# A change to a kernel

A Trainium2 kernel in raw Bass. Each change is traced through the code before it is run; then its result is given, and at the end why.

## The inputs

From the reference program:

~~~python
D_MODEL = 1024
BATCH = 1
SEQ = 512
DEPTH = 2
HEAD_DIM = 64
ROPE_DIMS = HEAD_DIM // 4
ROPE_THETA = 500000.0
Q_BLOCK = 128
CONV_W = 3
CONV_WIDTH = 512
DIFF_HEADS = 4
DIFF_V_DIM = 2 * HEAD_DIM
NSA_HEADS = 8
NSA_GROUPS = 2
NSA_HPG = NSA_HEADS // NSA_GROUPS
CMP_BLOCK = 32
CMP_STRIDE = 16
SEL_BLOCK = 64
SEL_TOPK = 16
N_LOCAL_SEL = 2
WINDOW = 512
PHI_HIDDEN = 128
BRANCH_WIDTH = 512
N_BRANCHES = 3
D_FF = 2816
ALPHA = (2 * DEPTH) ** 0.25
BETA = (8 * DEPTH) ** -0.25
LN_EPS = 1e-5
NEG = -1e30
BIG = 1e30
COL_SIZES = (CONV_WIDTH, CONV_WIDTH, CONV_WIDTH,
             DIFF_HEADS * 2 * HEAD_DIM, DIFF_HEADS * 2 * HEAD_DIM, DIFF_HEADS * DIFF_V_DIM,
             NSA_HEADS * HEAD_DIM, 6 * NSA_GROUPS * HEAD_DIM, N_BRANCHES * NSA_HEADS,
             N_BRANCHES * D_MODEL)
D_IN = sum(COL_SIZES)
SPLIT_POINTS = tuple(int(c) for c in np.cumsum(COL_SIZES)[:-1])
N_MIXERS = 2
N_A_LAYERS = (DEPTH + 1) // 2
N_B_LAYERS = DEPTH // 2
RMS_EPS = 1e-6
def setup_inputs(seed=0):
    out = dict(first_inputs(seed))
    for name, value in second_inputs(seed + 1).items():
        if name != "x":
            out[name + "_2"] = value
    return out
def setup_inputs(seed=0):
    import zlib
    import numpy as np
    out = dict(_drawn_inputs(seed))
    spreads = {}
    factors = {'diff_lambda': 2.957,
     'diff_subln': 6.569,
     'ffn_conv_b': 3.234,
     'a_gate_b_2': 8.0,
     'b_w1_2': 8.0,
     'b_w2_2': 8.0,
     'b_a0_2': 3.055,
     'b_a1_2': 3.023,
     'b_a2_2': 3.154,
     'b_gn_b_2': 8.0,
     'nsa_cmp_pos': 4.416,
     'a_conv_b_2': 3.256,
     'a_b_out_2': 3.48}
    for name, (base, spread) in spreads.items():
        noise = np.random.default_rng([zlib.crc32(name.encode()), seed]).standard_normal(out[name].shape)
        drawn = base * np.exp(spread * noise) if base else spread * noise
        out[name] = __import__('jax').numpy.asarray(drawn.astype(out[name].dtype))
    for name, factor in factors.items():
        out[name] = (out[name] * factor).astype(out[name].dtype)
    return out
~~~

## The kernel

This version passes the check below. Parts that the changes do not touch are left out, as marked.

~~~python
import concourse.bass as bass
from concourse import mybir
from concourse.alu_op_type import AluOpType as ALU
from contextlib import ExitStack
import math
import numpy as np
F32 = mybir.dt.float32
F32R = mybir.dt.float32r
ACT = mybir.ActivationFunctionType
AXX = mybir.AxisListType.X
P = 128
S = 512
D = 1024
KT = D // P
ST = S // P
DEPTH = 2
# ... lines 17 to 24 left out
FT = DFF // P
ALPHA = (2 * DEPTH) ** 0.25
# ... lines 27 to 29 left out
RING = 4
CHUNK = 8 * P
C_Z, C_DV, C_VSG, C_PHI, C_MERGE, C_WO, C_UP, C_DOWN = 28, 4, 4, 4, 36, 8, 2 * FT, 24
# ... lines 33 to 37 left out
B_MERGE = B_DV + C_DV - 1
B_WO = B_MERGE + C_MERGE
B_UP = B_WO + C_WO
B_DOWN = B_UP + C_UP
CPL = B_DOWN + C_DOWN
# ... lines 43 to 60 left out
for _name, _n in (("ident", P), ("lane", P), ("maskneg", P), ("mean", P), ("cmask", ST * NCMP),
# ... lines 62 to 79 left out
SUB = 32
# ... lines 81 to 112 left out
for _name, _n in (("ln", 2 * 6 * KT), ("mem_norm", KT), ("conv_w", 4 * KT), ("conv_b", KT), ("b_in", 2 * KT),
# ... lines 114 to 152 left out
def build(nc, a, out, stop=None):
    ctx = ExitStack()
    with ctx:
# ... lines 156 to 159 left out
        ps = ctx.enter_context(nc.psum_tensor("ps", [P, 8, 512], F32))
# ... lines 161 to 171 left out
        X, XL = over("X", 0, KT), over("X_lo", 0, KT, F32R)
        AH = over("source_hi", 8, KT, F32R)
        XH, XHF = AH, AH.bitcast(F32)
# ... lines 175 to 190 left out
        RS = sb("RS", [P, S])
        G0 = tiles(over("G0_a", 68, 5), over("G0_b", 53, 3))
        GATES = G0 + tiles(over("G1_a", 64, 4), over("G1_b", 32, 4), over("G2_a", 48, 4), over("G2_b", 40, 2), over("G2_c", 52, 1)) + [RS[:]]
# ... lines 194 to 223 left out
        def cst(name):
            c, n = CCOL[name]
            return CST[:, c:c + n]
# ... lines 227 to 230 left out
        used = sem("used")
# ... lines 232 to 245 left out
        cs_tr = sem("cs_tr")
        cs_pt = sem("cs_pt")
        cs_av = sem("cs_av")
        cs_out = sem("cs_out")
        lam_step = sem("lam_step")
        at_sc = sem("at_sc")
        at_max = sem("at_max")
        at_exp = sem("at_exp")
        at_comb = sem("at_comb")
        at_tr = sem("at_tr")
        at_pta, at_ptd = sem("at_pta"), sem("at_ptd")
        at_av = sem("at_av")
        at_out = sem("at_out")
        yb_step = sem("yb_step")
        ytr = sem("ytr")
        y_hi, y_lo = sem("y_hi"), sem("y_lo")
        const_r = sem("const_r")
        w_hi, w_lo = sem("w_hi"), sem("w_lo")
        sg = sem("sg")
        kv_swap = sem("kv_swap")
        mg = sem("mg")
        x1pre = sem("x1pre")
        x2pre = sem("x2pre")
        x1 = sem("x1")
        up_a = sem("up_a")
        up_c = sem("up_c")
# ... lines 272 to 279 stand in the diff
        JUNK = sb("JUNK", [P, 1])
        PAR2 = sb("PAR2", [P, NPAR2])
        LRU = sb("LRU", [P, 4, KT])
        lane0 = CCOL["lane"][0]
        MID = CST[:, lane0:lane0 + 3 * KT * NC].rearrange("p (a n c) -> p a n c", a=3, n=KT)
        MN = MEMT.rearrange("p t n -> p (t n)").rearrange("p (k s) -> p k s", k=KT)
        CST2 = CST2T.rearrange("p t n -> p (t n)")
        MK = Z[:, 8:12, :].rearrange("p k s -> p (k s)").rearrange("p (k s) -> p k s", k=KT)
        MV = Z[:, 12:16, :].rearrange("p k s -> p (k s)").rearrange("p (k n) -> p k n", k=2)
        MNH, MNL = [t.rearrange("p t n -> p (t n)").rearrange("p (k s) -> p k s", k=KT) for t in (MEM_HI, MEM_LO)]
        MNHF = MNH.bitcast(F32)
        MP = T[:, 0:4, :].rearrange("p k s -> p (k s)").rearrange("p (u h s) -> p u h s", u=2, h=MH)
        SPARE = RHF[:].rearrange("p j (e s) -> p (j e) s", e=2)
        VSGF = VSG[:].rearrange("p t n -> p (t n)")
        CSF = CS[:].rearrange("p t h n -> p (t h n)")
        cos0 = CCOL["cos"][0]
        MIX = [[T[:, n, :] for n in range(KT)], [SPARE[:, n, :] for n in range(KT)]]
        TW, TA_, TG = Y[0:HD, 8, :], Y[HD:P, 8, :], Y[:, 10, :]
        AR = over("AR", 8, 2 * KT).rearrange("p (a n) s -> p a n s", a=2)
        TURNING = [t.rearrange("p n s -> p (n s)").rearrange("p (l i c x) -> p l i c x", l=2, i=2, c=NC)
                   for t in (Y[:, 0:KT, :], Z[:, 8:16, :], Z[:, 16:24, :], YL[:, 0:KT, :])]
        BH, KH, VH, OUT_LOW = [[t[:, n // QU, n % 2, :, n % QU // 2 * CH:n % QU // 2 * CH + CH] for n in range(KT)] for t in TURNING]
        def by_chunk(x):
            return x.rearrange("p (c t) -> p c t", c=NC)
        def four_heads(x):
            return x.rearrange("p (b i) t -> p b i t", b=2)
# ... lines 306 to 316 left out
        PU = RS[:].rearrange("p (a q i) -> p a q i", a=2, q=QU)
# ... lines 318 to 320 left out
        TMP = [RS[:], over("TMP", 72, 1)[:, 0, :]]
# ... lines 322 to 361 left out
        OUT_AT = {i: at for at, i in enumerate((2, 4, 6, 8, 10, 12))}
        IN_AT = {i: at for at, i in enumerate((0, 3, 5, 9, 11))}
# ... lines 364 to 391 left out
        kk = {k: sem(f"kk_{k}") for k in ("sum", "root", "cast", "done")}
# ... lines 393 to 403 left out
        def _(sp):
            for j in range(RING):
                sp.dma_start(ring[:, j, :], a["weights"][j]).then_inc(landed[j], 16)
                if j < 2:
                    for h in (2 * j, 2 * j + 1):
                        two = slice(2 * h, 2 * h + 2)
                        sp.dma_start(X[:, two, :], a["x"][:, two, :]).then_inc(x_in[h], 16)
            sp.dma_start(CST[:], a["cst"]).then_inc(cst_in, 16)
# ... lines 412 to 426 left out
            for n in range(0, KT, 2):
                sp.wait_ge(xr2, 6 * KT + n // 2 + 1)
                sp.wait_ge(in_add, len(IN_AT) + n // 2 + 1)
                sp.dma_start(out[:, n:n + 2, :], X[:, n:n + 2, :]).then_inc(out_done, 16)
            sp.wait_ge(out_done, KT // 2 * 16)
        @block.tensor
        def _(pe):
# ... lines 434 to 440 left out
            def warm(bank, n, t=CST):
                for _ in range(n):
                    mm(ps[:, bank, :], cst("mean"), t[:, 0:S], start=True, stop=True)
# ... lines 444 to 451 left out
            def first_quad(split, bank, hi, lo, ready, base, step=1, banks_free=None, lanes=RING - 1, before=None, skewed=False, late=None):
                def step_of(k, j):
                    pe.wait_ge(ready, base + step * (k + 1))
# ... lines 455 to 468 left out
                        step_of(2, j)
                    for k in range(3):
                        step_of(k, 2)
                for k in range(3 if skewed else 0, KT):
                    if before is not None and k == before[0]:
                        before[1]()
                    for j in range(lanes):
                        step_of(k, j)
                for j in range(lanes, RING):
                    if banks_free is not None:
                        pe.wait_ge(banks_free[0], banks_free[1] + (j + 1))
                    product(split + j, j, bank + j, hi, lo)
            def product(split, j, bank, hi, lo, between={}):
                pe.wait_ge(w_lo, split + 1)
                for k in range(KT):
                    if k in between:
                        between[k]()
                    ins = three(ps[:, bank, :], wh(j, k), wl(j, k), tile(hi, k), tile(lo, k), k == 0, k == KT - 1)
                ins.then_inc(used, 1)
            def tokens(split, j, part, n, bank=0):
                pe.wait_ge(w_lo, split + 1)
                for t in range(ST):
                    for e in range(2):
                        k, c = 2 * part + e, slice(t * P, t * P + P)
                        ins = three(ps[:, bank + t, 0:n], XH[:, k, c], XL[:, k, c], RH[:, j, e * 512:e * 512 + n],
# ... lines 494 to 500 stand in the diff
                    ins = mm(ps[b * 32:b * 32 + 32, bank, 0:P], cst("mean")[:, 0:32], src[:, b * P:b * P + P], start=start, stop=stop)
                return ins
            def from_block(bank):
                for b in range(ST):
                    row = cst("ident")[:, b * 32:b * 32 + 1].to_broadcast([P, P])
                    ins = mm(ps[:, bank, b * P:b * P + P], row, RS[:, 0:P], start=True, stop=True)
                return ins
            def sums(l, i):
                at = l * 2 + i
                pe.wait_ge(ln["dve"], at * LN_DVE + LN_SUM)
                mm(ps[:, 4, :], cst("mean"), RS[:], start=True, stop=False)
                by_block(7, RS[:], True, False)
                pe.wait_ge(ln["qadd"], at * (KT - 3) + KT - 3)
                by_block(5, QSUM, True, False)
            def sums_of(l, i, n):
                at, last = l * 2 + i, n == KT - 1
                pe.wait_ge(ln["xc"], at * KT + n + 1)
# ... lines 518 to 528 stand in the diff
            def scores(l, u):
                kind, qi, which = UNITS[u]
                W = (qi + 1) * P
                if u > 0:
                    pe.wait_ge(at_exp, 2 * (l * NU + u))
                for m in ((0, 1, 2, 3) if kind == "diff" else (0, 2, 1, 3)):
                    if kind == "diff":
                        h, o = 2 * which + m // 2, (m % 2) * HD
                        q, k = Z[o:o + HD, Z_DQ + h, qi * P:W], Z[o:o + HD, Z_DK + h, 0:W]
                    else:
                        o, r = (m // 2) * HD, 2 * which + m % 2
                        q, k = Z[o:o + HD, Z_NQ + r, qi * P:W], Z[o:o + HD, Z_KS + kind, 0:W]
                    mm(ps[:, m, 0:W], q, k, start=True, stop=False)
                for m in range(4):
                    ins = mm(ps[:, m, qi * P:W], MASK[:, 0:P], MASK[:, P:2 * P], start=False, stop=True)
                ins.then_inc(at_sc, 1)
            def copied(at):
                pe.wait_ge(at_pta if at[0] == "act" else at_ptd, at[1])
            def turn(l, u, i):
                kind, qi, which = UNITS[u]
                pe.wait_ge(at_comb, half_done(l, u, i))
                if i < 2 and U_CS <= u < U_SEL:
                    pe.wait_ge(cs_pt, l * ST + u - U_CS + 1)
                elif copy_before(l, u, i) is not None:
                    copied(copy_before(l, u, i))
                m = 2 * i if kind == "diff" else i
                for kb in range(qi + 1):
                    ins = nc.tensor.transpose(ps[:, 4 + i % 2, kb * P:kb * P + P],
                                              PROB[:, (u % 2) * 4 + m, kb * P:kb * P + P], cst("ident"))
# ... lines 558 to 582 left out
            for l in range(DEPTH):
                Q = l * (CPL // RING)
                W0 = l * SPL
                if l == 0:
                    pe.wait_ge(zeros, 1)
                    for _ in range(4):
                        mm(ps[:, 7, :], RS[:, 0:P], RS[:], start=True, stop=True)
                first_quad(W0, 0, XH, XL, x_ready, l * 16, 2, (zc, l * C_Z), 1 if l == 0 else RING - 1)
                with pe.Fori(1, Z_DQ // RING) as i:
                    for j in range(RING):
                        pe.wait_ge(zc, l * C_Z + i * RING + (j + 1))
                        product(W0 + i * RING + j, j, j, XH, XL)
                pe.wait_ge(cst_in, 16)
                pe.wait_ge(const_r, 1)
                for q in range(Z_DQ // RING, C_Z // RING):
                    for j in range(RING):
                        pe.wait_ge(zc, l * C_Z + q * RING + (j + 1))
                        product(W0 + q * RING + j, j, j, XH, XL)
# ... lines 601 to 607 left out
                for c in range(C_PHI):
                    kv, j = c // 2, (B_PHI + c) % RING
                    arrived(Q + (B_PHI + c) // RING, j)
# ... lines 611 to 618 left out
                for kv in range(2):
                    ins = nc.tensor.transpose(ps[:, 6, kv * NB:kv * NB + NB], HB[:, kv, :], cst("ident")[0:NB, 0:NB])
# ... lines 621 to 639 left out
                def turn_cs(u, qi):
# ... lines 641 to 643 left out
                    for h in range(NH):
                        ins = nc.tensor.transpose(ps[0:NCMP, 4 + h // 4, (h % 4) * P:(h % 4) * P + P], CS[:, qi, h, :], cst("ident"))
# ... lines 646 to 652 left out
                for u in range(NU):
# ... lines 654 to 667 left out
                    product(W0 + (n_split(B_MERGE) + u), u % RING, 7, XH, XL, between)
                    values(l, u)
                def turn_diff():
# ... lines 671 to 673 left out
                    for c in range(4):
                        for t in range(ST):
                            ins = nc.tensor.transpose(ps[:, 4 + c, t * P:t * P + P], YB[:, t, c, :], cst("ident"))
# ... lines 677 to 694 left out
                first_quad(W0 + n_split(B_WO), 0, MR, ML, y_lo, l * Y_N + 12, 1, (mg, l * 24 + 24), skewed=True)
                shift(l, 0)
                for j in range(RING):
                    pe.wait_ge(x1pre, l * RING + RING + (j + 1))
                    product(W0 + (n_split(B_WO) + RING + j), j, j, MR, ML)
                sums(l, 0)
# ... lines 701 to 706 left out
                with pe.Fori(1, C_UP // RING) as i:
                    for j in range(RING):
                        pe.wait_ge(up_c, l * C_UP + i * RING + (j + 1))
                        product(W0 + i * RING + (n_split(B_UP) + j), j, j, XH, XL)
                for i in range(2):
                    if i == 1:
                        shift(l, 1)
                    for n in range(4):
                        pe.wait_ge(up_c, l * C_UP + C_UP + n + 1)
                        pe.wait_ge(x2pre, l * RING + (i * RING + n + 1))
                        last = i == 1 and n == RING - 1
                        if last:
                            sums(l, 1)
                        for c in range(3):
                            f = 3 * n + c
                            pe.wait_ge(up_h, l * FT + min(8 * c + 8, FT) + 2)
                            pe.wait_ge(w_lo, W0 + (i * 12 + n_split(B_DOWN) + f + 1))
                            for k in range(8 * c, min(8 * c + 8, FT)):
                                if last and k == FT - 2:
# ... lines 726 to 741 left out
            def mem_squares():
                pe.wait_ge(scaled, 4 + KT)
                pe.wait_ge(mem_y, 1)
                mm(ps[:, 5, 0:S2], cst("mean"), MSUM, start=True, stop=True)
                for t in range(2):
                    ins = mm(ps[:, 5, S2 + t:S2 + t + 1], MSUM[:, t * P:t * P + P], cst("mean")[:, 0:1], start=True, stop=True)
# ... lines 748 to 753 left out
            def gemm(first, tiles, hi, lo, free, base, src, bank=0, event=None, before=None, skewed=False, second=None, third=None, lanes=RING - 1, late=None):
                done = 0
                if src is not None:
                    first_quad(n_split(first), bank, hi, lo, src_lo, src, 1, (free, base), lanes, before, skewed, late)
                    done = 1
                if second is not None:
                    second()
                if event is not None:
                    other = (bank + RING) % 8
                    for j in range(RING):
                        if j == 1:
                            pe.wait_ge(in_add, IN_AT[event] + 1)
                            mm(ps[:, other + 3, :], cst("mean"), SQX[:, 0, :], start=True, stop=True).then_inc(rms_var, 1)
                        if j == 3:
                            pe.wait_ge(rms_std, event + 1)
                        product(n_split(first) + RING + j, j, other + j, hi, lo)
                    done = 2
                    if tiles > 2 * RING:
                        for j in range(RING):
                            pe.wait_ge(free, base + RING + j + 1)
                            product(n_split(first) + 2 * RING + j, j, bank + j, hi, lo)
                        done = 3
                if third is not None:
                    third()
                if tiles > done * RING:
                    with pe.Fori(done, tiles // RING) as i:
                        for j in range(RING):
                            pe.wait_ge(free, i * RING + (base + j + 1))
                            product(i * RING + (n_split(first) + j), j, bank + j, hi, lo)
            def tail(l):
# ... lines 784 to 814 left out
                def turned2(qi):
                    pe.wait_ge(m_p, l * ST + qi + 1)
                    for kb in range(2):
                        if 1 <= qi < ST - 1:
                            pe.wait_ge(m_pt, l * 2 * ST + 2 * (qi - 1) + kb + 1)
                        for h in range(MH):
                            ins = nc.tensor.transpose(ps[:, MEM_TURNED[qi] + kb, h * P:h * P + P],
                                                      MP[:, qi % 2, h, kb * P:kb * P + P], cst("ident"))
# ... lines 823 to 893 left out
            for c in range(C_MK):
                if c == 1:
                    rms_spread(6)
                if c == 4:
                    for n in range(KT):
                        pe.wait_ge(rms_sq, 7 * KT + n + 1)
                        ins = mm(ps[:, 0, :], cst("mean"), SQX[:, n, :], start=(n == 0), stop=(n == KT - 1))
# ... lines 901 to 916 left out
            def head_cast(bank, n):
                for b in range(ST):
                    for e in range(2):
                        own = b * 32 + 2 * n + e
                        ins = mm(ps[e * HD:e * HD + HD, bank, b * P:b * P + P], cst("ident")[:, own:own + 1].to_broadcast([P, HD]), ROWS,
# ... lines 922 to 986 left out
            def kk_cast(n):
                if n >= 2:
                    pe.wait_ge(kk["done"], n - 1)
# ... lines 990 to 1052 left out
            def turn_tokens(u):
                B, n0, t, c = unit(u)
                for i in range(QU // 2):
                    x = slice(i * P, i * P + P)
                    for src, dst in zip(TURNING, (TOK_BK[:, 0, x], TOK_BK[:, 1, x], TOK_V[:, x])):
                        ins = nc.tensor.transpose(dst, src[:, u % 2, i, c, :], cst("ident"))
# ... lines 1059 to 1134 left out
            def turn_output(u):
                pe.wait_ge(rw["yn"], u + 1)
                TURNED = turned_at(u)[0]
                for i in range(QU // 2):
                    ins = nc.tensor.transpose(TURNED[:, i::QU // 2, :], YTOK[u % 2][:, 2 * i:2 * i + 2, :].rearrange("p e x -> p (e x)"), cst("ident"))
# ... lines 1140 to 1188 left out
        def _(act):
# ... lines 1190 to 1193 left out
            def ahead(quad, j, end=None):
                if end is None or quad * RING + j + 3 < end:
                    round_chunk(quad + (j + 3) // RING, (j + 3) % RING)
# ... lines 1197 to 1202 left out
            def squared(l, i, n):
                at = l * 2 + i
                if n == KT - 3:
                    av(JUNK[:], cst("eps"), ACT.Sqrt)
                act.wait_ge(ln["xc"], at * KT + n + 1)
                if n >= 2:
                    act.wait_ge(ln["qadd"], at * (KT - 3) + max(1, n - 2))
                av(SQ[n % 2], X[:, n, :], ACT.Square).then_inc(ln["act"], 1)
            def layer_norm(l, i, bias, following):
                s, at = ln, l * 2 + i
                slot = following * RING - 1
                act.wait_ge(s["sums"], at * LN_SUMS + LN_MEAN)
                av(SQ[KT % 2][:, 0:P], ps[:, 7, 0:P], ACT.Square).then_inc(s["act"], 1)
                ahead(slot // RING, slot % RING)
                act.wait_ge(s["dve"], at * LN_DVE + LN_VAR)
                av(RS[:, 0:P], QSUM[:, 0:P], ACT.Sqrt, bias=cst("eps")).then_inc(s["act"], 1)
                last_slot(following)
                if at == 2 * DEPTH - 1:
                    act.wait_ge(par2_in, 16)
                    for n in range(KT):
                        act.wait_ge(s["y"], at * KT + n + 1)
                        av(X[:, n, :], X[:, n, :], ACT.Identity, bias=par(bias, n, 1)).then_inc(xr2, 1)
                        if n >= 1:
                            av(SQX[:, n - 1, :], X[:, n - 1, :], ACT.Square).then_inc(rms_sq, 1)
                        act.wait_ge(xr2, n + 1)
                        av(AH[:, n, :], X[:, n, :], ACT.Copy, scale=par2("ln", n, 1)).then_inc(src_hi, 1)
                    av(SQX[:, KT - 1, :], X[:, KT - 1, :], ACT.Square).then_inc(rms_sq, 1)
                else:
                    for n in range(KT):
                        act.wait_ge(s["y"], at * KT + n + 1)
                        av(XH[:, n, :], X[:, n, :], ACT.Identity, bias=par(bias, n, 1)).then_inc(s["hi"], 1)
            act.sem_inc(zc, 4)
            act.sem_inc(mg, 4)
            act.sem_inc(x1pre, 4)
            act.sem_inc(x2pre, 4)
            act.sem_inc(up_c, 4)
            act.sem_inc(up_h, 2)
            for free in (scaled, t_ready, mup_r, rkv):
                act.sem_inc(free, 4)
            for j in range(RING - 1):
                round_chunk(0, j)
                if j < 2:
                    for n in range(j * KT // 2, (j + 1) * KT // 2):
                        if n % 2 == 0:
                            act.wait_ge(x_in[n // 2], 16)
                        av(XH[:, n, :], X[:, n, :], ACT.Copy).then_inc(src_hi, 1)
            last_slot(0)
            act.wait_ge(cst_in, 16)
            for l in range(DEPTH):
                C, Q = l * CPL, l * (CPL // RING)
                act.wait_ge(x_ready, l * 16 + 16)
                act.dma_start(PAR[:], a["par"][l]).then_inc(par_in, 16)
                for j in range(RING):
                    act.wait_ge(used, C + j + 1)
                    if j:
                        ahead(Q, j)
# ... lines 1259 to 1274 left out
                with act.Fori(1, Z_DQ // RING) as i:
                    for j in range(RING):
                        act.wait_ge(used, C + i * RING + (j + 1))
                        ahead(Q + i, j)
                        av(Z[:, bass.ds(i * RING + j, 1), :], ps[:, j:j + 1, :], ACT.Copy).then_inc(zc, 1)
                for g in range(len(ROPE_GROUPS)):
                    q, first = Z_DQ // RING + g, ROPE_GROUPS[g][0]
                    for j in range(RING):
                        act.wait_ge(used, C + q * RING + (j + 1))
                        ahead(Q + q, j)
# ... lines 1285 to 1288 left out
                def passed(c):
                    act.wait_ge(used, C + c + 1)
                    if not B_PHI <= c + 3 < B_DV:
                        round_chunk(Q + (c + 3) // RING, (c + 3) % RING)
# ... lines 1293 to 1324 left out
                def gate(g):
                    act.wait_ge(used, C + B_MERGE + g + 1)
                    av(GATES[g], ps[:, 7, :], ACT.Tanh, scale=0.5).then_inc(sg, 1)
                    ahead(Q + (B_MERGE + g) // RING, g % RING)
                for m in range(4):
                    exps(0, m)
                for u in range(NU):
# ... lines 1332 to 1359 left out
                    if U_SEL + 4 <= u < U_SEL + 8:
                        c = u - (U_SEL + 4)
                        av(YH[c], Y[:, c, :], ACT.Copy).then_inc(y_hi, 1)
                    if u == U_SEL + 8:
                        act.wait_ge(yb_step, l * 7 + 5)
                        av(MS[:, 1, :], MS[:, 0, :], ACT.Sqrt, bias=cst("eps"), scale=1.0 / P).then_inc(yb_step, 1)
                act.wait_ge(at_out, l * NU + NU)
                for c in range(4):
                    av(YH[8 + c], YC[:, c, :], ACT.Copy).then_inc(y_hi, 1)
                def diff_high():
                    for c in range(4):
                        act.wait_ge(ytr, l * 4 + c + 1)
                        av(YH[4 + c], ps[:, 4 + c, :], ACT.Copy, scale=LAM[:, 2 * HD + 6:2 * HD + 7]).then_inc(y_hi, 1)
                def merged_high(*tiles):
                    for n in tiles:
                        act.wait_ge(mg, l * 24 + 4 + 16 + n + 1)
                        av(MR[n], M[n], ACT.Copy, scale=0.5).then_inc(y_hi, 1)
                for c in range(12):
                    act.wait_ge(used, C + B_BR + c + 1)
                    ahead(Q + (B_BR + c) // RING, c % RING)
                    if c == 0:
                        diff_high()
                    if c >= 9:
                        merged_high(2 * (c - 9), 2 * (c - 9) + 1)
                last_slot(Q + B_WO // RING)
# ... lines 1385 to 1394 stand in the diff
                layer_norm(l, 0, "ln1_b", Q + B_UP // RING)
                def up(i, first):
                    for e in range(2):
                        act.wait_ge(up_h, l * FT + i * 2 + (e + 1))
                        for v in range(2):
                            j = 2 * e + v
                            act.wait_ge(used, C + B_UP + i * RING + (j + 1))
                            if j or not first:
                                ahead(Q + B_UP // RING + i, j)
                            f = i * 2 + (e + v * FT)
                            av(T1[:, j, :], ps[:, j, :], ACT.Identity, bias=PAR[:, bass.ds(f + PCOL["up_b"][0], 1)],
                               scale=PAR[:, bass.ds(f + (PCOL["up_w"][0] + 2 * 2 * FT), 1)]).then_inc(up_a, 1)
                        act.wait_ge(up_c, l * C_UP + i * RING + (2 * e + 5))
                        av(T1[:, 4 + e, :], T1[:, 2 * e, :], ACT.Gelu).then_inc(up_g, 1)
                up(0, True)
                with act.Fori(1, C_UP // RING) as i:
# ... lines 1411 to 1420 stand in the diff
                layer_norm(l, 1, "ln2_b", Q + CPL // RING)
            def root_table():
                av(JUNK[:], par2("rms_eps"), ACT.Sqrt)
            def root(i, bank=5, cols=S):
                act.wait_ge(rms_var, i + 1)
                av(RS[:, 0:cols], ps[:, bank, 0:cols], ACT.Sqrt, bias=par2("rms_eps")).then_inc(rms_std, 1)
            def late_tiles(c):
                return () if c <= RING else range(2 * (c - RING - 1), 2 * (c - RING) + (c == KT)) if c <= KT else (c,)
            def split_in(residual, gain, first=0, end=KT + 1):
                for n in range(first, end):
                    if n < KT:
                        act.wait_ge(xr2, residual * KT + n + 1)
                        av(AH[:, n, :], X[:, n, :], ACT.Copy, scale=gain[:, n:n + 1]).then_inc(src_hi, 1)
                    if n >= 1:
                        av(SQX[:, n - 1, :], X[:, n - 1, :], ACT.Square).then_inc(rms_sq, 1)
            def gain(l, i):
                return par2("ln", (l * 6 + i) * KT, KT)
            def squared(i, n, src, **kw):
                if n >= 2:
                    act.wait_ge(out_add, OUT_AT[i] * (KT - 2) + max(1, n - 2))
                av(SQ2[n % 2], src, ACT.Square, **kw).then_inc(rms_sq, 1)
            def out_tiles(first, i, gain, bank=0, bias=None):
                for n in range(KT):
                    if n == KT - 1:
                        root_table()
# ... lines 1446 to 1453 left out
                    if n:
                        ahead((first + n) // RING, n % RING)
            def copies(first, tiles, dst, at, done, func=ACT.Copy, cols=S, bias=None, bank=0, split=True, end=None):
                def quad(i):
                    for j in range(RING):
                        act.wait_ge(used, i * RING + (first + j + 1))
                        if split:
                            ahead(i + first // RING, j, end)
                        kw = {} if bias is None else {"bias": PAR2[:, bass.ds(i * RING + (bias + j), 1)]}
                        av(dst[:, bass.ds(i * RING + (at + j), 1), :], ps[:, bank + j:bank + j + 1, 0:cols], func, **kw).then_inc(done, 1)
# ... lines 1464 to 1467 left out
            def rounded(hi, src, ready, base):
                for n in range(KT):
                    act.wait_ge(ready, base + n + 1)
                    av(hi[:, n, :], src[:, n, :], ACT.Copy).then_inc(src_hi, 1)
            def tail(l):
                B = B_TAIL0 if l == 0 else B_TAIL1
                def passed(c):
                    act.wait_ge(used, B + c + 1)
                    ahead((B + c) // RING, c % RING)
# ... lines 1477 to 1490 left out
                for c in range(C_MQ):
# ... lines 1492 to 1494 left out
                    if c:
                        ahead((B + RING + c) // RING, c % RING)
# ... lines 1497 to 1531 left out
                for h in range(2):
# ... lines 1533 to 1539 left out
                    if h == 0:
                        for c in range(C_HUP):
# ... lines 1542 to 1544 left out
                            if c:
                                ahead((U + c) // RING, c % RING)
                            for n in late_tiles(c):
                                up_squares(n // RING, n % RING)
                    else:
                        with act.Fori(0, C_HUP // RING) as i:
                            for j in range(RING):
                                act.wait_ge(used, i * RING + (U + j + 1))
                                ahead(i + U // RING, j)
                                up_squares(i, j)
                    for c in range(C_HDN):
                        act.wait_ge(used, U + C_HUP + c + 1)
                        ahead((U + C_HUP + c) // RING, c % RING, B + C_TAIL)
# ... lines 1558 to 1573 left out
            for c in range(C_LRU_IN):
# ... lines 1575 to 1577 left out
                if c:
                    ahead((B_LRU + c) // RING, c % RING, B_LRU + C_LRU_IN)
# ... lines 1580 to 1640 left out
            for n in range(KT):
                act.wait_ge(xr2, 3 * KT + n + 1)
                av(SQX[:, n, :], X[:, n, :], ACT.Square).then_inc(rms_sq, 1)
# ... lines 1644 to 1809 left out
            output_high(RU - 1)
            last_slot(B_RWO // RING)
            act.dma_start(MK, D3).then_inc(keys_moved, 16)
            av(MNH, MN, ACT.Copy).then_inc(mem_hi, 1)
            out_tiles(B_RWO, 8, gain(1, 1))
            root(8, 5, P)
            tail(1)
        @block.vector
        def _(dve):
            v = nc.vector
            tt, ts, stt = v.tensor_tensor, v.tensor_scalar, v.scalar_tensor_tensor
            def remainder(lo, whole, hi, done, each=1):
                tt(lo, whole, hi, ALU.subtract).then_inc(done, each)
            def layer_norm(l, i, gain, bias, done, each):
                s, at = ln, l * 2 + i
                def less(*tiles):
                    for n in tiles:
                        tt(X[:, n, :], X[:, n, :], ps[:, 4, :], ALU.subtract)
                def low(n):
                    if at == 2 * DEPTH - 1:
                        dve.wait_ge(src_hi, HI0 + SRC["lru_in"] + n + 1)
                        stt(NL[:, n, :], X[:, n, :], par2("ln", n, 1), XHF[:, n, :], ALU.mult, ALU.subtract).then_inc(src_lo, 1)
                    else:
                        dve.wait_ge(s["hi"], at * KT + n + 1)
                        stt(XL[:, n, :], X[:, n, :], par(bias, n, 1), XHF[:, n, :], ALU.add, ALU.subtract).then_inc(done, each)
# ... lines 1835 to 1844 stand in the diff
                for t in range(KT + 1):
                    dve.drain()
                    if t == 1:
                        low(0)
                    if t < KT:
                        stt(X[:, t, :], X[:, t, :], par(gain, t, 1), ps[:, 6, :], ALU.mult, ALU.mult).then_inc(s["y"], 1)
                    if 2 <= t + 2 < KT:
                        less(t + 2)
                    if t >= 2:
                        low(t - 1)
# ... lines 1855 to 1867 stand in the diff
                for n in range(RING):
# ... lines 1869 to 1896 stand in the diff
            def maxima(l, u):
                W = (UNITS[u][1] + 1) * P
                dve.wait_ge(at_sc, l * NU + u + 1)
                for i in range(2):
                    two = slice(2 * i, 2 * i + 2)
                    v.tensor_reduce(AM[:, u % 2, 0, two], ps[:, two, 0:W], AXX, ALU.max)
                    dve.drain()
                    ts(AM[:, u % 2, 1, two], AM[:, u % 2, 0, two], -SCALE, None, ALU.mult).then_inc(at_max, 1)
            def factors(l, u, i):
                kind, qi, which = UNITS[u]
                W, b, m = (qi + 1) * P, (u % 2) * 4, 2 * i
                f = AM[:, u % 2, 3, m:m + 2]
                dve.wait_ge(at_exp, 2 * (l * NU + u) + i + 1)
                v.reciprocal(f, AM[:, u % 2, 2, m:m + 2])
                dve.drain()
                if kind == "diff":
                    ts(f[:, 1:2], f[:, 1:2], LAM[:, 2 * HD + 5:2 * HD + 6], None, ALU.mult)
                    dve.drain()
                    ts(PROB[:, b + m + 1, 0:W], PROB[:, b + m + 1, 0:W], f[:, 1:2], None, ALU.mult)
                    dve.drain()
                    ins = stt(PROB[:, b + m, 0:W], PROB[:, b + m, 0:W], f[:, 0:1], PROB[:, b + m + 1, 0:W], ALU.mult, ALU.add)
                else:
                    h = i * HPG + 2 * which
                    tt(f, f, GSIG[:, qi, 1 + kind, h:h + 2], ALU.mult)
                    dve.drain()
# ... lines 1922 to 1939 left out
            v.memset(RS[:], 0.0).then_inc(zeros, 1)
            for n in range(KT):
                dve.wait_ge(src_hi, n + 1)
                remainder(XL[:, n, :], X[:, n, :], XHF[:, n, :], x_ready, 2)
            dve.wait_ge(cst_in, 16)
            v.tensor_copy(MASK[:, 0:P], cst("ident"))
            v.tensor_copy(MASK[:, P:2 * P], cst("maskneg")).then_inc(const_r, 1)
            for l in range(DEPTH):
                C = l * CPL
# ... lines 1949 to 1962 left out
                for k in (1, 0):
                    dve.drain()
                    for c in range(4):
                        y = Y[:, c, 2 - k:S]
                        stt(y, SCR[:, 4 + c, 0:S - 2 + k], par("conv_a", 4 * k + c, 1), y, ALU.mult, ALU.add)
# ... lines 1968 to 1971 left out
                def turn(g):
                    first, r0, parts = ROPE_GROUPS[g]
                    dve.wait_ge(rot[g % 2], (l * 2 + g // 2 + 1) * 64)
                    for a, b in parts:
                        pair, z = PAIR[g % 2][:, a:b, :], Z[:, first + a:first + b, :]
                        table = lambda name: cst(name).unsqueeze(1).to_broadcast([P, b - a, S])
# ... lines 1978 to 2009 left out
                cm = cst("cmask").rearrange("p (t n) -> p t n", t=ST)
                cv = cst("cvalid").rearrange("p (t n) -> p t n", t=ST)
# ... lines 2012 to 2079 left out
                def diff_low():
                    for c in range(4):
                        dve.wait_ge(y_hi, l * Y_N + 8 + c + 1)
                        stt(YLs[4 + c], ps[:, 4 + c, :], LAM[:, 2 * HD + 6:2 * HD + 7], YH[4 + c].bitcast(F32),
                            ALU.mult, ALU.subtract).then_inc(y_lo, 1)
                def merged_low(n):
                    dve.wait_ge(y_hi, l * Y_N + 12 + n + 1)
                    stt(ML[n], M[n], 0.5, MR[n].bitcast(F32), ALU.mult, ALU.subtract).then_inc(y_lo, 1)
                for b in range(3):
                    for n in range(KT):
# ... lines 2090 to 2094 left out
                        ins = stt(g, g, 1.0, ps[:, n % 4, :], ALU.add, ALU.mult)
# ... lines 2096 to 2103 left out
                whole_residual(l, 0, C + B_WO, 1, x1pre)
                layer_norm(l, 0, "ln1_g", "ln1_b", x1, 1)
                with dve.Fori(0, C_UP // RING) as i:
                    for e in range(2):
                        for b in range(2):
# ... lines 2109 to 2111 left out
                            for k in (1, 0):
                                y = T1[:, j, 2 - k:S]
                                ins = stt(y, ps[:, j, 0:S - 2 + k], PAR[:, bass.ds(f + (PCOL["up_w"][0] + k * 2 * FT), 1)], y, ALU.mult, ALU.add)
# ... lines 2115 to 2125 left out
                whole_residual(l, 1, C + B_DOWN, 3, x2pre)
                layer_norm(l, 1, "ln2_g", "ln2_b", x_ready, 2)
            def inverse_root(i, cols=S):
                dve.wait_ge(rms_std, i + 1)
                v.reciprocal(RS[:, 0:cols], RS[:, 0:cols])
# ... lines 2131 to 2138 left out
            def low_of(gain, base):
                def part(n):
                    dve.wait_ge(src_hi, HI0 + base + n + 1)
                    stt(NL[:, n, :], X[:, n, :], gain[:, n:n + 1], XHF[:, n, :], ALU.mult, ALU.subtract).then_inc(src_lo, 1)
                return part
            def residual(i, lo=None):
                dve.wait_ge(rms_std, i + 1)
                v.reciprocal(RS[:, 0:P], RS[:, 0:P]).then_inc(rms_inv, 1)
                dve.wait_ge(rms_fac, OUT_AT[i] + 1)
                scaled_n = ps[:, SCALED_BANK[i], :]
                for t in range(KT + 1):
# ... lines 2150 to 2154 left out
                    if t < KT:
                        dve.drain()
                        tt(X[:, t, :], X[:, t, :], scaled_n, ALU.add).then_inc(xr2, 1)
                dve.drain()
            def last_residual(i):
                dve.wait_ge(rms_std, i + 1)
                v.reciprocal(RS[:, 0:P], RS[:, 0:P]).then_inc(rms_inv, 1)
                dve.wait_ge(rms_fac, OUT_AT[i] + 1)
                for t in range(0, KT, 2):
# ... lines 2164 to 2167 left out
                    tt(X[:, t + 1, :], X[:, t + 1, :], scaled_n, ALU.add).then_inc(xr2, 1)
# ... lines 2169 to 2176 left out
            def remainders(lo, whole, base, first=0, end=KT):
                for n in range(first, end):
                    dve.wait_ge(src_hi, HI0 + base + n + 1)
                    remainder(lo[:, n, :], whole[:, n, :], XHF[:, n, :], src_lo)
            def gain(l, i):
                return par2("ln", (l * 6 + i) * KT, KT)
            def tail(l):
# ... lines 2184 to 2187 left out
                for n in range(KT):
                    dve.wait_ge(used, B + RING + n + 1)
                    tt(Z[:, n, :], ps[:, n, :], RS[:], ALU.mult).then_inc(scaled, 1)
# ... lines 2191 to 2205 left out
                for c in range(KT):
                    dve.wait_ge(src_hi, HI0 + SRC[f"o{l}"] + c + 1)
                    remainder(YL[:, c, :], ps[:, c % 4, :], XHF[:, c, :], src_lo)
# ... lines 2209 to 2212 left out
                for h in range(2):
                    U = B + B_MFF + h * (C_HUP + C_HDN)
                    def up(i, bank):
                        for j in range(RING):
                            dve.wait_ge(used, i * RING + (U + j + 1))
                            stt(RELU[:, j, :], ps[:, bank + j, :], 0.0, RS[:], ALU.max, ALU.mult).then_inc(mup_r, 1)
# ... lines 2219 to 2236 left out
            def lru_scaled(*tiles):
                for n in tiles:
                    dve.wait_ge(used, B_LRU + n + 1)
                    tt(Z[:, n, :], ps[:, n if n < KT else n % RING, :], RS[:], ALU.mult).then_inc(scaled, 1)
# ... lines 2241 to 2283 left out
            for n0 in (0, 4):
# ... lines 2285 to 2287 left out
                for k in (2, 1, 0):
# ... lines 2289 to 2291 left out
                    for n in range(n0, n0 + 4):
                        y = Z[:, 16 + n, 3 - k:S]
                        ins = stt(y, Z[:, 8 + n, 0:S - 3 + k], par2("conv_w", k * KT + n, 1), y, ALU.mult, ALU.add)
# ... lines 2295 to 2301 left out
            for half in range(2):
# ... lines 2303 to 2308 left out
                for n in tiles:
                    dve.wait_ge(lru_ea, 12 * half + 4 + 2 * (n % 4) + 1)
                    stt(Z[:, 8 + n, :], N[:, n, :], 1.0, Z[:, 8 + n, :], ALU.add, ALU.mult).then_inc(lru_dve, 1)
# ... lines 2312 to 2336 left out
            def mixed(m, mu, n):
                stt(MIX[m % 2][n], Y[:, n, :], par2("mu", mu * KT + n, 1), N[:, n, :], ALU.mult, ALU.add).then_inc(mix, 1)
            ts(GB[:], par2("k_a"), -1.0, 1.0, ALU.mult, ALU.add)
            inverse_root(7)
            for n0 in range(0, KT, 2):
                for n in (n0, n0 + 1):
                    stt(N[:, n, :], X[:, n, :], gain(1, 0)[:, n:n + 1], RS[:], ALU.mult, ALU.mult)
# ... lines 2344 to 2375 left out
            for n in range(KT):
# ... lines 2377 to 2380 left out
                tt(a, a, ps[:, 4 + n % 2, :], ALU.mult).then_inc(kk["done"], 1)
# ... lines 2382 to 2388 left out
                stt(a4[:, :, 1:CH], a4[:, :, 1:CH], -1.0, e4[:, :, 0:CH - 1], ALU.mult, ALU.mult)
                stt(a4[:, :, 0], a4[:, :, 0], -1.0, MID[:, 0, n, :], ALU.mult, ALU.mult)
                tt(b, b, VH[n], ALU.mult).then_inc(rw["hat"], 1)
            def r_hat(n):
# ... lines 2393 to 2397 left out
                stt(by_chunk(TMP[n % 2]), by_chunk(AR[:, 0, n, :]), par2("r_k", n, 1), KH[n], ALU.mult, ALU.mult).then_inc(rw["prod"], 1)
# ... lines 2399 to 2430 left out
            def masked(u, src, ready, mask, dst, done):
                B, n0, t, c = unit(u)
                dve.wait_ge(rw[ready], u + 1)
                m = cst2(mask).unsqueeze(1).to_broadcast([P, QU, 2 * CH]).rearrange("p (b q) x -> p b q x", b=2)
                tt(B[dst].rearrange("p (b q) a t -> p b q (a t)", b=2), src.rearrange("p b (q x) -> p b q x", q=2), m, ALU.mult).then_inc(rw[done], 1)
# ... lines 2436 to 2444 left out
            def centered(u):
# ... lines 2446 to 2449 left out
                stt(y, per_head(GN1), -1.0 / HD, y, ALU.mult, ALU.add).then_inc(rw["center"], 1)
# ... lines 2451 to 2470 left out
            def output_low(u):
# ... lines 2472 to 2476 left out
                ins = tt(out_of(3, u % 2, c), out_of(0, u % 2, c), four_heads(XHF[:, n0:n0 + QU, t]), ALU.subtract)
# ... lines 2478 to 2530 left out
        def _(pool):
# ... lines 2532 to 2554 left out
            for u in range(RU):
# ... lines 2556 to 2572 left out
                for b in range(P // SUB):
                    rows, at = slice(b * SUB, b * SUB + SUB), b % 2 * SUB
                    ins = nc.gpsimd.tensor_copy(B["xt"][rows, :, at:at + SUB], B["xd"][rows])
# ... lines 2576 to 2580 left out
            for t in range(0, KT, 2):
                pool.wait_ge(out_add, len(OUT_AT) * (KT - 2) + t // 2 + 1)
                nc.gpsimd.tensor_tensor(X[:, t, :], X[:, t, :], N[:, t, :], ALU.add).then_inc(in_add, 1)
# ... lines 2584 to 2653 left out
def second_params(i):
    f = np.float32
    part = {
        "ln": _cols(i["ln_gains_2"]), "mem_norm": _cols(i["mem_norm_2"]), "conv_w": _cols(i["a_conv_w_2"]),
# ... lines 2658 to 2676 left out
def constants():
# ... lines 2678 to 2690 left out
    part = {
        "ident": np.eye(P, dtype=f), "lane": np.zeros((P, P), f), "maskneg": np.where(k[None, :] > k[:, None], f(NEG), f(0)),
        "mean": np.full((P, P), 1.0 / D, f), "cmask": np.where(valid, f(0), f(NEG)).reshape(P, -1),
# ... lines 2694 to 2696 left out
def kernel(**inputs):
# ... lines 2698 to 2701 left out
    arrays = {
# ... lines 2703 to 2705 left out
        "cst": constants(), "par2": second_params(i), "cst2": second_constants(),
# ... lines 2707 to 2714 left out
~~~

## The check

Each version is built for the chip and then run in the instruction-level simulator with its race detector on. The run must end, and the outputs must be finite and agree with the reference within bounds. A version can fail by a data race, a semaphore race, a deadlock, NaN or inf, wrong values, a read of memory that it has not written, or a refusal by the build. The simulator fills memory that was never written with NaN and refuses most reads of bytes that still belong to an earlier tile. The race detector takes semaphore waits and drains, with what follows from them, as order. Queue order serves between TensorE's matmuls and transposes, except in the row-tile case below; on another engine it does not order a compute instruction's write after an earlier compute instruction's read, whatever the distance. It also counts as data races, when nothing orders them, two engines on one PSUM bank and 32-partition quadrant, reads included; two matmuls from different row tiles of one tiling mode into one bank and quadrant; and two Pool instructions in which different Q7 cores both read or both write the same 16 partitions, the cores being counted from each operand's start partition. A wait on an engine's compute instruction covers its earlier compute instructions. Most reads of SBUF or PSUM bytes last written under another tensor's name are refused, padding included.

## Change 1, to the kernel above

~~~diff
--- before.py
+++ after.py
@@ -272,8 +272,8 @@
         up_g = sem("up_g")
         up_h = sem("up_h")
         ln = {k: sem(f"ln_{k}") for k in ("dve", "xc", "qadd", "sums", "act", "y", "hi")}
-        LN_DVE, LN_FIRST, LN_SUM, LN_VAR, LN_ROOT = 4, 1, 2, 3, 4
-        LN_SUMS, LN_SHIFT, LN_MEAN, LN_SQMEAN, LN_SPREAD = 4, 1, 2, 3, 4
+        LN_DVE, LN_SUM, LN_VAR, LN_ROOT = 3, 1, 2, 3
+        LN_SUMS, LN_SHIFT, LN_MEAN, LN_SQMEAN, LN_WIDE, LN_SPREAD = 5, 1, 2, 3, 4, 5
         LN_ACT, LN_MSQ, LN_STD = KT + 2, KT + 1, KT + 2
         SQ = [T1[:, 4, :], T1[:, 5, :]]
         QSUM, SHIFT = T1[:, 6, :], T1[:, 7, :]
@@ -494,7 +494,7 @@
                                     RL[:, j, e * 512:e * 512 + n], k == 0, k == KT - 1)
                 ins.then_inc(used, 1)
             def shift(l, i):
-                pe.wait_ge(ln["dve"], (l * 2 + i) * LN_DVE + LN_FIRST)
+                pe.wait_ge((x1pre, x2pre)[i], l * RING + RING + 1)
                 mm(ps[:, 4, :], cst("mean"), X[:, 0, :], start=True, stop=True).then_inc(ln["sums"], 1)
             def by_block(bank, src, start, stop):
                 for b in range(ST):
@@ -518,11 +518,13 @@
                 ins = by_block(7, X[:, n, :], False, last)
                 if last:
                     ins.then_inc(ln["sums"], 1)
-                mm(ps[:, 4, :], cst("mean"), X[:, n, :], start=False, stop=last)
+                if not last:
+                    mm(ps[:, 4, :], cst("mean"), X[:, n, :], start=False, stop=False)
                 pe.wait_ge(ln["act"], at * LN_ACT + n + 1)
                 ins = by_block(5, SQ[n % 2], False, last)
                 if last:
                     ins.then_inc(ln["sums"], 1)
+                    mm(ps[:, 4, :], cst("mean"), X[:, n, :], start=False, stop=True).then_inc(ln["sums"], 1)
             def spread(l, i):
                 pe.wait_ge(ln["dve"], (l * 2 + i) * LN_DVE + LN_ROOT)
                 from_block(6).then_inc(ln["sums"], 1)
@@ -1385,10 +1387,10 @@
                 merged_high(6, 7)
                 for c in range(C_WO):
                     act.wait_ge(used, C + B_WO + c + 1)
+                    if 0 < c < C_WO - 1:
+                        ahead(Q + (B_WO + c) // RING, c % RING)
                     if c >= RING:
                         squared(l, 0, c)
-                    if 0 < c < C_WO - 1:
-                        ahead(Q + (B_WO + c) // RING, c % RING)
                     if c == RING - 1:
                         for n in range(RING):
                             squared(l, 0, n)
@@ -1411,10 +1413,10 @@
                     up(i, False)
                 for c in range(C_DOWN):
                     act.wait_ge(used, C + (B_DOWN + c + 1))
+                    if c < C_DOWN - 1:
+                        ahead(Q + (B_DOWN + c) // RING, c % RING)
                     if c % 3 == 2 and c // 3 >= RING:
                         squared(l, 1, c // 3)
-                    if c < C_DOWN - 1:
-                        ahead(Q + (B_DOWN + c) // RING, c % RING)
                     if c == 3 * RING - 1:
                         for n in range(RING):
                             squared(l, 1, n)
@@ -1835,10 +1837,10 @@
                 dve.wait_ge(s["act"], at * LN_ACT + LN_MSQ)
                 dve.wait_ge(s["sums"], at * LN_SUMS + LN_SQMEAN)
                 tt(QSUM[:, 0:P], ps[:, 5, 0:P], SQ[KT % 2][:, 0:P], ALU.subtract).then_inc(s["dve"], 1)
-                less(0)
                 dve.wait_ge(s["act"], at * LN_ACT + LN_STD)
                 v.reciprocal(RS[:, 0:P], RS[:, 0:P]).then_inc(s["dve"], 1)
-                less(1)
+                dve.wait_ge(s["sums"], at * LN_SUMS + LN_WIDE)
+                less(0, 1)
                 if at == 2 * DEPTH - 1:
                     dve.wait_ge(par2_in, 16)
                 dve.wait_ge(s["sums"], at * LN_SUMS + LN_SPREAD)
@@ -1855,13 +1857,13 @@
             def whole_residual(l, i, ready, each, done):
                 s, at = ln, l * 2 + i
                 xl = XL.bitcast(F32)
+                sum_x, sum_q, SHIFT = [ps[:, b, :] for b in (5, 6, 7)]
                 for n in range(RING):
+                    product = ps[:, n, :]
                     dve.wait_ge(used, ready + each * (n + 1))
-                    stt(X[:, n, :], xl[:, n, :], ALPHA, ps[:, n, :], ALU.mult, ALU.add).then_inc(done, 1)
+                    stt(product, xl[:, n, :], ALPHA, product, ALU.mult, ALU.add)
                     dve.drain()
-                    ins = stt(X[:, n, :], XHF[:, n, :], ALPHA, X[:, n, :], ALU.mult, ALU.add)
-                    if n == 0:
-                        ins.then_inc(s["dve"], 1)
+                    stt(X[:, n, :], XHF[:, n, :], ALPHA, product, ALU.mult, ALU.add).then_inc(done, 1)
                 dve.wait_ge(s["sums"], at * LN_SUMS + LN_SHIFT)
                 ts(SHIFT, ps[:, 4, :], float(KT), None, ALU.mult)
                 dve.drain()
@@ -1869,28 +1871,32 @@
                     tt(X[:, n, :], X[:, n, :], SHIFT, ALU.subtract).then_inc(s["xc"], 1)
                 def squares(n):
                     dve.wait_ge(s["act"], at * LN_ACT + n + 1)
-                    tt(QSUM, SQ[0] if n == 1 else QSUM, SQ[n % 2], ALU.add).then_inc(s["qadd"], 1)
-                def ahead_of(n):
+                    tt(QSUM if n == KT - 3 else sum_q, SQ[0] if n == 1 else sum_q, SQ[n % 2], ALU.add).then_inc(s["qadd"], 1)
+                def shifted_low(n):
                     stt(X[:, n, :], xl[:, n, :], ALPHA, SHIFT, ALU.mult, ALU.subtract)
-                    dve.drain()
-                    stt(X[:, n, :], XHF[:, n, :], ALPHA, X[:, n, :], ALU.mult, ALU.add)
                 dve.drain()
-                tt(RS[:], X[:, 0, :], X[:, 1, :], ALU.add)
+                tt(sum_x, X[:, 0, :], X[:, 1, :], ALU.add)
                 squares(1)
-                ahead_of(RING)
+                for n in range(RING, KT):
+                    shifted_low(n)
                 for n in (2, 3):
                     dve.drain()
-                    tt(RS[:], RS[:], X[:, n, :], ALU.add)
+                    tt(sum_x, sum_x, X[:, n, :], ALU.add)
                     squares(n)
                 for n in range(RING, KT):
+                    product, high = ps[:, n - RING, :], XHF[:, n, :]
+                    last = n == KT - 1
+                    if last:
+                        dve.drain()
+                        stt(X[:, n, :], high, ALPHA, X[:, n, :], ALU.mult, ALU.add)
+                    dve.wait_ge(used, ready + each * (n + 1))
+                    if not last:
+                        stt(product, high, ALPHA, product, ALU.mult, ALU.add)
                     dve.drain()
-                    dve.wait_ge(used, ready + each * (n + 1))
-                    tt(X[:, n, :], X[:, n, :], ps[:, n - RING, :], ALU.add).then_inc(s["xc"], 1)
-                    if n + 1 < KT:
-                        ahead_of(n + 1)
+                    tt(X[:, n, :], X[:, n, :], product, ALU.add).then_inc(s["xc"], 1)
                     if n < KT - 2:
                         dve.drain()
-                        ins = tt(RS[:], RS[:], X[:, n, :], ALU.add)
+                        ins = tt(RS[:] if n == KT - 3 else sum_x, sum_x, X[:, n, :], ALU.add)
                         if n == KT - 3:
                             ins.then_inc(s["dve"], 1)
                         squares(n)
~~~

### Trace

1. Hunks in order.
 - Constants: `LN_FIRST` is dropped, `LN_DVE` goes from 4 to 3, `LN_WIDE` is new, `LN_SUMS` goes from 4 to 5.
 - `shift`: the wait moves from `ln["dve"]` to `x1pre`/`x2pre`.
 - `sums_of`: the last matmul into bank 4 moves behind bank 5's and increments `ln["sums"]`.
 - ACT, two loops: `ahead` moves before `squared`.
 - DVE `layer_norm`: `less(0)` and `less(1)` move behind a wait on `LN_WIDE`.
 - `whole_residual`: running sums and `SHIFT` move into PSUM banks 5, 6, 7; the products are updated in place in banks 0 to 3; `done` moves to the second `stt`; tiles 4 to 7 are re-associated.

2. Do the counts fit the constants? DVE increments `s["dve"]` at the RS sum of tile 5 (1), the QSUM subtract (2) and the reciprocal (3): three, with SUM, VAR, ROOT = 1, 2, 3. PE increments `sums` in `shift` (1), last `by_block(7)` (2), last `by_block(5)` (3), the bank 4 matmul (4) and `from_block(6)` (5). These match SHIFT, MEAN, SQMEAN, WIDE, SPREAD. `at` = 3 begins at 9 and 15, consistently. The only printed user of `LN_FIRST` was `shift`; left-out lines cannot be judged.

3. Does `shift` wait for the right write? ACT gives `x1pre` 4 at the start, and DVE adds one per tile 0 to 3. For l=0 the wait is 5, for l=1 it is 9: the first tile of that layer. The increment now sits on `stt(X[:, n, :], XHF[:, n, :], ALPHA, product, ...)`, the final write of X tile 0, so PE reads a finished tile. The next product waits at `x1pre` 5 as well, so no new kind of wait appears. For i=1, `shift` stands ahead of the second half, and `x2pre` reaches 5 from the first three products of tile 0, which PE has already issued. No cycle forms. Bank 4's earlier DVE readers precede that increment on DVE and are covered by it.

4. Can PE overwrite bank j while DVE still uses it? First `stt(product, xl..., product)`, then a drain, then the `stt` that reads `product` and increments `done`. PE's second-round product j waits `x1pre` l*4+4+j+1, and the down loop waits `x2pre` l*4+(i*4+n+1). Both come after the last DVE read of bank n. DVE touches the bank again only after `used` `ready + each*(n+1)`; for n=4 that is 5 products, or 15 in the down case. The restarted product overwrites what DVE left, through `start` on its first matmul. Before the next use of banks 0 to 3, PE needs x1, x_ready or (after the last norm) src_lo data that DVE produces later.

5. Are the operands legal? The Trainium skill's PSUM page allows VectorE one tensor input from PSUM and 4-byte writes there. `stt(product, xl, ALPHA, product)` has one; `tt(sum_x, sum_x, X)` has one; `tt(sum_q, sum_q, SQ)` has one; `squares(1)` reads SQ[0] and SQ[1], both SBUF; `shifted_low` reads SHIFT only; `ts(SHIFT, ps[:, 4, :])` reads one. All F32. Legal.

6. Who else is in banks 5, 6, 7 when DVE starts there? The first write is `ts(SHIFT, ...)` after `LN_SHIFT`, so every PE instruction before `shift` has completed. For i=0, ACT last read banks 4 to 7 in `diff_high`, whose y_hi increments DVE awaited in `diff_low`; the gates on bank 7 came before on ACT. For i=1, ACT read `ps[:, 7, 0:P]` in the first layer norm, which DVE awaited at `LN_MSQ`; banks 5 and 6 had only DVE as reader there, with drains since. After `shift`, PE's printed work in the WO part is products into banks 0 to 3, then `sums`. In the down part lines 726 to 741 are left out; what is printed places `sums` before the last tile.

7. When does PE return to them? `sums` waits `LN_SUM`, carried by `tt(RS[:], sum_x, X[:, 5, :])`, the last access to bank 5. Bank 7's last readers, the four `shifted_low`, precede it. So `by_block(7, ...)` and `by_block(5, QSUM, ...)` meet nothing of DVE. The latter also waits for qadd 5: squares 1, 2, 3, 4, 5 give five, and the fifth writes QSUM in SBUF, where PE can read it. Bank 6 is last read by that same `squares(5)`, which the wait for qadd 5 covers; `from_block(6)` waits for ROOT, far behind.

8. DVE's own hazards, run by hand. After SHIFT there is a drain, four subtracts, a drain, then sum_x = X0+X1, sum_q = SQ0+SQ1 and four `shifted_low`. n=2: drain, sum_x += X2, sum_q += SQ0. n=3: the same with SQ1. n=4: bank 0 += high·ALPHA, drain, X4 += bank 0, drain, sum_x += X4, sum_q += SQ0. n=5: bank 1, drain, X5, drain, RS = sum_x + X5, QSUM = sum_q + SQ1. n=6: bank 2, drain, X6. n=7: drain, X7 += high·ALPHA, wait, drain, X7 += bank 3. Every reuse on the queue has a drain between: X7's `shifted_low` write is far ahead of its read, and both sums are separated at each trip. A missing contribution? Tile 7 receives low, −SHIFT, high and product; tiles 4 to 6 receive the same four, re-associated. Tiles 0 to 5 are in RS, and PE adds 6 and 7.

9. ACT's order: `squared(n)` waits for xc n+1 and qadd max(1, n−2). For n=2 that is `squares(1)`, for n=7 `squares(5)`, whose read frees SQ[1]. Does `ahead` first block anything? At c=4 `used` c+1 has been met, and rounding the next chunk only serves PE's later products. DVE tile c needs `used`, and the ACT square follows. `round_chunk` is left out, but its move ahead takes away a dependence on DVE. In the WO part PE's wait for `ln["act"]` stands behind the products.

10. The moved bank 4 matmul. On the last tile, `by_block(7)` signals MEAN, `by_block(5)` SQMEAN, and only then is bank 4 finished. ACT then reads bank 7 and DVE bank 5 while PE writes bank 4: separate banks. ACT's square into SQ[0] follows MEAN, which covers PE's read of SQ[0] for tile 6 in `by_block(5)`. Could DVE read bank 4 too early? `less(0, 1)` stands behind `LN_WIDE`, and all later `less` calls follow. X7 is read by that matmul before `less(7)`. RS is rewritten by ACT after VAR, beyond PE's reads of RS. `spread` waits for ROOT, which needs no WIDE, so no cycle arises. The first `less` writes are separated from the first scale by the drain at t=0, and X tiles 0 and 1 were read by ACT before awaited `act` counts.

11. Weighing: no fault was found. The riskiest new access is the DVE accumulator in bank 5 and `SHIFT` in bank 7 against PE's `by_block`; it is closed by `pe.wait_ge(ln["dve"], at * LN_DVE + LN_SUM)` with the increment on the RS sum. What remains is unseen PE work in the left-out lines around the down products. The forecast is a pass.

Verdict before the run: it passes the check (chance of passing: 88 in 100).

### Result

The version passed the check.

## Why change 1 passed

A near version failed with a data race:

~~~text
RaceCondition: Single-core race (core 0)
READ(X_51) without proper synchronization with prior op WRITE(X_51) which is DVE instruction #507, but this READ is only synchronized with DVE instructions through #506.
Prior Instruction I-20418 : DVE TensorScalarPtr out=[dt.float32@X_51_set:[[4096, 128], [1, 512]]] in=[dt.float32@source_hi_53_set:[[4096, 128], [1, 512]], 1.4142135623730951, dt.float32@ps_set:[[4096, 128], [1, 512]]] op0=AluOpType.mult reverse0=False op1=AluOpType.add reverse1=False apply_transpose=False is_tensor_scalar_addr=False is_scalar_tensor_tensor=True is_tensor_tensor_scan=False negate_second_output=False  update:S[x1pre]++1
[cut]
~~~

From that version to this one:

~~~diff
--- before.py
+++ after.py
@@ -273,5 +273,5 @@
         up_h = sem("up_h")
         ln = {k: sem(f"ln_{k}") for k in ("dve", "xc", "qadd", "sums", "act", "y", "hi")}
-        LN_DVE, LN_FIRST, LN_SUM, LN_VAR, LN_ROOT = 4, 1, 2, 3, 4
+        LN_DVE, LN_SUM, LN_VAR, LN_ROOT = 3, 1, 2, 3
         LN_SUMS, LN_SHIFT, LN_MEAN, LN_SQMEAN, LN_WIDE, LN_SPREAD = 5, 1, 2, 3, 4, 5
         LN_ACT, LN_MSQ, LN_STD = KT + 2, KT + 1, KT + 2
@@ -495,5 +495,5 @@
                 ins.then_inc(used, 1)
             def shift(l, i):
-                pe.wait_ge(ln["dve"], (l * 2 + i) * LN_DVE + LN_FIRST)
+                pe.wait_ge((x1pre, x2pre)[i], l * RING + RING + 1)
                 mm(ps[:, 4, :], cst("mean"), X[:, 0, :], start=True, stop=True).then_inc(ln["sums"], 1)
             def by_block(bank, src, start, stop):
@@ -1865,6 +1865,4 @@
                     dve.drain()
                     stt(X[:, n, :], XHF[:, n, :], ALPHA, product, ALU.mult, ALU.add).then_inc(done, 1)
-                    if n == 0:
-                        dve.sem_inc(s["dve"], 1)
                 dve.wait_ge(s["sums"], at * LN_SUMS + LN_SHIFT)
                 ts(SHIFT, ps[:, 4, :], float(KT), None, ALU.mult)
~~~

The easiest place to break was PE's early read of tile 0 in `shift`, `mm(ps[:, 4, :], cst("mean"), X[:, 0, :], ...)`. It must follow the second `stt` of `whole_residual`, which writes X from `XHF` and `product`.

This version waits with `pe.wait_ge((x1pre, x2pre)[i], l * RING + RING + 1)`. That semaphore is raised by `.then_inc(done, 1)` on that very `stt`. With 4 preset and four tiles per layer, the wait is 5 for l=0 and 9 for l=1, exactly tile 0.

The near version waited on `LN_FIRST`, raised by a separate `dve.sem_inc(s["dve"], 1)`. Its message says the READ of X_51 is ordered only through DVE #506, while #507 wrote it. #507 is the `stt` from source_hi and PSUM with `update:S[x1pre]++1`. The reader is cut from the message; it is likely `shift`'s matmul.

The deciding rule is on the Trainium skill's PSUM page: semaphore ops run on the sequencer, which waits for earlier instructions to be dispatched, not completed, so the increment belongs on the producing instruction. The message agrees. With the extra increment gone, DVE raises `s["dve"]` three times per norm, matching `LN_DVE` = 3. A chip run is not run.

The trace in hindsight. The forecast was right. Step 3 decided it: it tied the new wait to the increment on the final write of tile 0 and counted 5 and 9 correctly. Step 2 closed the matching recount of `LN_DVE`. 

The final step ranked the accumulator in bank 5 and `SHIFT` in bank 7 as riskiest, whereas the near version broke at the access closed in step 3. Steps 6, 9 and 11 leaned partly on left-out lines: the PE work at lines 726 to 741 and the body of `round_chunk`. The pass settles that doubt for the simulator only.

To carry over. When a consumer's wait is moved to another semaphore, check that the increment sits on the instruction writing the bytes read or on a later compute instruction of that engine, not on a separate `sem_inc` behind it with no wait or drain that covers the write between, and recount both semaphores per round.
